# A change to a kernel

A Trainium2 kernel in Tile. Each change is traced through the code before it is run; then its result is given, and at the end why.

## The inputs

From the reference program:

~~~python
D_MODEL = 1024
BATCH = 1
SEQ = 256
DEPTH = 1
DEC_BATCH = 1
DEC_SEQ = 1024
PAST_LEN = 512
GRID_W = 64
D_BRANCH = 512
D_POOL = D_BRANCH
POOL_WINDOWS = (2, 4, 8, 16)
N_POOL_GROUPS = 4
POOL_GROUP = D_POOL // N_POOL_GROUPS
D_SGU = D_BRANCH
N_SGU_GROUPS = 4
SGU_GROUP = D_SGU // N_SGU_GROUPS
CHUNK = 128
D_MLSTM = D_BRANCH
N_MLSTM_HEADS = 4
HEAD_DIM = D_MLSTM // N_MLSTM_HEADS
MLSTM_CHUNK = 64
N_BRANCH = 3
D_FF = 4 * D_MODEL
EPS = 1e-6
IN_WIDTHS = (D_POOL, D_SGU, D_SGU, D_MLSTM, D_MLSTM, D_MLSTM, D_MLSTM, 4 * N_MLSTM_HEADS)
D_IN = D_POOL + 2 * D_SGU + 4 * D_MLSTM + 4 * N_MLSTM_HEADS + N_BRANCH * D_MODEL
kernel_name = "hybrid_pool_sgu_mlstm_diffusion_step"
_drawn_inputs = setup_inputs
def setup_inputs(seed: int = 0) -> dict:
    key = jax.random.key(seed)
    ks = jax.random.split(key, 25)
    f32 = jnp.float32
    H, Dh, D = N_MLSTM_HEADS, HEAD_DIM, D_MODEL
    def nrm(k, shape, s):
        return jax.random.normal(k, shape, f32) * s
    f_bias = 3.0 + 3.0 * jnp.linspace(0.0, 1.0, H, dtype=f32)
    b_i = nrm(ks[12], (DEPTH, 2 * H), 0.1)
    b_f = jnp.tile(f_bias, 2)[None, :] + nrm(ks[13], (DEPTH, 2 * H), 0.1)
    return {
        "x_prompt": nrm(ks[0], (BATCH, SEQ, D), 1.0),
        "x_sample": nrm(ks[1], (DEC_BATCH, DEC_SEQ, D), 1.0),
        "state_C": nrm(ks[2], (DEC_BATCH, DEPTH, 2, H, Dh, Dh), 0.1),
        "state_n": nrm(ks[3], (DEC_BATCH, DEPTH, 2, H, Dh), 0.1),
        "state_m": 1.0 + nrm(ks[4], (DEC_BATCH, DEPTH, 2, H), 0.5),
        "c": nrm(ks[5], (DEC_BATCH, D), 1.0),
        "c_ctx": nrm(ks[6], (D,), 1.0),
        "w_ada": nrm(ks[7], (DEPTH, D, 6 * D), 0.5 * D ** -0.5),
        "b_ada": nrm(ks[8], (DEPTH, 6 * D), 0.01),
        "g_norm1": 1.0 + nrm(ks[9], (DEPTH, D), 0.05),
        "g_norm2": 1.0 + nrm(ks[10], (DEPTH, D), 0.05),
        "w_in": nrm(ks[11], (DEPTH, D, D_IN), D ** -0.5),
        "b_gates": jnp.concatenate([b_i, b_f], axis=-1),
        "w_pool": nrm(ks[14], (DEPTH, N_POOL_GROUPS, POOL_GROUP, POOL_GROUP), POOL_GROUP ** -0.5),
        "pool_scale": 1.0 + nrm(ks[15], (DEPTH, D_POOL), 0.1),
        "g_sgu": 1.0 + nrm(ks[16], (DEPTH, D_SGU), 0.05),
        "w_sgu": nrm(ks[17], (DEPTH, N_SGU_GROUPS, CHUNK, CHUNK), CHUNK ** -0.5),
        "b_sgu": 1.0 + nrm(ks[18], (DEPTH, N_SGU_GROUPS, CHUNK), 0.1),
        "g_mlstm": 1.0 + nrm(ks[19], (DEPTH, D_MLSTM), 0.05),
        "w_branch": nrm(ks[20], (DEPTH, N_BRANCH, D_BRANCH, D), D_BRANCH ** -0.5),
        "w_out": nrm(ks[21], (DEPTH, D, D), D ** -0.5),
        "w_ff1": nrm(ks[22], (DEPTH, D, D_FF), D ** -0.5),
        "w_ff2": nrm(ks[23], (DEPTH, D_FF, D), D_FF ** -0.5),
        "g_final": 1.0 + nrm(ks[24], (D,), 0.05),
    }
def setup_inputs(seed=0):
    import zlib
    import numpy as np
    out = dict(_drawn_inputs(seed))
    spreads = {}
    factors = {'state_C': 5.62,
     'state_n': 8.0,
     'state_m': 8.0,
     'pool_scale': 3.369,
     'g_sgu': 5.996,
     'b_sgu': 3.218,
     'g_mlstm': 23.32,
     'g_norm2': 4.325}
    for name, (base, spread) in spreads.items():
        noise = np.random.default_rng([zlib.crc32(name.encode()), seed]).standard_normal(out[name].shape)
        drawn = base * np.exp(spread * noise) if base else spread * noise
        out[name] = __import__('jax').numpy.asarray(drawn.astype(out[name].dtype))
    for name, factor in factors.items():
        out[name] = (out[name] * factor).astype(out[name].dtype)
    return out
~~~

## The kernel

This version passes the check below. Parts that the changes do not touch are left out, as marked.

~~~python
from contextlib import ExitStack
import concourse.bass as bass
import concourse.tile as tile
from concourse import mybir
from concourse._compat import with_exitstack
F32 = mybir.dt.float32
F32R = mybir.dt.float32r
AF = mybir.ActivationFunctionType
ALU = mybir.AluOpType
PSUM = bass.MemoryType.PSUM
DRAM = bass.MemoryType.DRAM
P = 128
D = 1024
KT = D // P
NSAMP = 1024
T = 1280
NT = T // P
GROUPS = ((0, 512), (512, 512), (1024, 256))
H = 4
EPS = 1e-6
POOL_WINDOWS = (2, 4, 8, 16)
GRID_W = 64
GRID_H = NSAMP // GRID_W
PCW = NSAMP + 256
NFF = 32
NTMP, NRAW, NHL = 5, 2, 3
POOL_LO = (2, 5)
I_XP, I_SU, I_Q, I_K, I_V, I_O, I_BR = 0, 4, 8, 12, 16, 20, 24
C_COND, C_BA, C_G1, C_G2, C_PS, C_GS, C_GM, NCOLS = 0, 16, 32, 40, 48, 52, 56, 60
class Pinned:
    def __init__(self, tc, eng):
        self.tc, self.eng = tc, eng
    def __getattr__(self, op):
        def run(*args, **kw):
            return self.tc.keep_in_program_order(getattr(self.eng, op)(*args, **kw))
        return run
@with_exitstack
def hybrid_step(
    ctx: ExitStack,
    tc: tile.TileContext,
    xs, cols, consts, sel8, w_ada, b_ada, w_in, w_sv, w_gate, bg, m0, w_branch, w_out,
    w_ff1, w_ff2, w_pool, w_sgu, b_sgu, pcnt, state, gfin,
    y_out, st_out, m_out,
):
    nc = tc.nc
    engines = nc.vector, nc.scalar, nc.gpsimd, nc.tensor
    V, A, G, PE = engines
    SP = nc.sync
    cp = ctx.enter_context(tc.tile_pool(name="cp", bufs=1))
    dp = ctx.enter_context(tc.tile_pool(name="dp", bufs=1, space=DRAM))
    pa, pw = ExitStack(), ExitStack()
    sp = pa.enter_context(tc.tile_pool(name="sp", bufs=59))
    wp = pw.enter_context(tc.tile_pool(name="wp", bufs=NRAW))
    tp = pw.enter_context(tc.tile_pool(name="tp", bufs=NTMP))
    pp = pa.enter_context(tc.tile_pool(name="pp", bufs=3, space=PSUM))
    def slot(name, dt=F32R):
        return sp.tile([P, 512], dt, tag="s", name=name)
    def tmp(name, dt=F32):
        return tp.tile([P, 512], dt, tag="t", name=name)
    def ps_mm(name):
        return pp.tile([P, 512], F32, tag="mm", name=name, bufs=3)
    def ps_sd(name):
        return pp.tile([P, 512], F32, tag="sd", name=name, bufs=5)
    def small(shape, name, bufs=4):
        return cp.tile(shape, F32, tag=f"sm{shape[-1]}", name=name, bufs=bufs)
    def fetch_w(src, name):
        raw = wp.tile([P, 1024], F32, tag="raw", name=f"raw_{name}")
        SP.dma_start(raw, src)
        return raw
    def load_w(src, name, raw=None, eng=V):
        raw = fetch_w(src, name) if raw is None else raw
        hi = wp.tile([P, 1024], F32R, tag="hi", name=f"hi_{name}", bufs=NHL)
        lo = wp.tile([P, 1024], F32R, tag="lo", name=f"lo_{name}", bufs=NHL)
        A.copy(hi, raw)
        eng.tensor_tensor(lo, raw, hi.bitcast(F32), ALU.subtract)
        return hi, lo
    def split_pair(name):
        parts = []
        for g in (0, 1):
            hi, lo = slot(f"{name}h{g}"), slot(f"{name}l{g}")
            parts.append((hi, lo))
        c = slot(f"{name}c")
        parts.append((c[:, 0:256], c[:, 256:512]))
        return parts
    def split_part(name, g):
        if g < 2:
            return slot(f"{name}h{g}"), slot(f"{name}l{g}")
        c = slot(f"{name}c")
        return c[:, 0:256], c[:, 256:512]
    def put_split(part, val):
        hi, lo = part
        V.tensor_copy(hi, val)
        V.tensor_tensor(lo, val, hi.bitcast(F32), ALU.subtract)
    def dense(ps, w, acts, g, ks=range(KT)):
        n = GROUPS[g][1]
        whi, wlo = w
        for k in ks:
            ahi, alo = acts[k][g]
            s = slice(k * P, (k + 1) * P)
            PE.matmul(ps[:, :n], whi[:, s], ahi, start=k == 0, stop=False)
            PE.matmul(ps[:, :n], whi[:, s], alo, start=False, stop=False)
            PE.matmul(ps[:, :n], wlo[:, s], ahi, start=False, stop=k == KT - 1)
    def rstd_of(ssq, n, name):
        r = small([P, 16], f"rs_{name}")
        V.tensor_scalar(r[:, :n], ssq, 1.0 / n_of[name[0]], EPS, ALU.mult, ALU.add)
        G.tensor_tensor(r[:, :n], r[:, :n], neghalf[:, :n], ALU.pow)
        return r
    n_of = {"x": D, "f": D, "v": 512, "h": P}
    ccol = cp.tile([P, NCOLS], F32, name="ccol")
    shl = cp.tile([P, KT, 4], F32R, name="shl")
    z = cp.tile([P, 10 * D], F32, name="z")
    cp.tile([P, 24], F32, name="pad1")
    cst = cp.tile([P, 3 * P + 2], F32, name="cst")
# ... lines 114 to 117 left out
    neghalf = cp.tile([P, 16], F32, name="neghalf")
    V.memset(neghalf, -0.5)
    a1 = cp.tile([P, KT, 2], F32, name="a1")
    sh1 = cp.tile([P, KT, 2], F32, name="sh1")
    scr_ya = dp.tile([2, H, P, T], F32, name="scr_ya")
    scr_yb = dp.tile([2, H, P, T], F32, name="scr_yb")
    scr_yc = dp.tile([2, H, P, T], F32, name="scr_yc")
    scr_u = [[dp.tile([P, 512], F32, name=f"scr_u{g}{k}") for k in range(KT)] for g in range(2)]
    scr_mod = dp.tile([2, 4 * D], F32, name="scr_mod")
    xt = [z[:, i * D : (i + 1) * D] for i in range(NT)]
    for i in range(4):
        SP.dma_start(xt[i], xs[i])
    def norm_rows(x, n, name):
        sq = small([P, 2], f"sq_{name}")
        for hf in (0, 1):
            junk = tmp(f"junk_{name}{hf}")
            A.activation(junk, x[:, hf * 512 : hf * 512 + 512], AF.Square, accum_out=sq[:, hf : hf + 1])
        s1 = small([P, 1], f"s1_{name}")
        V.tensor_tensor(s1, sq[:, 0:1], sq[:, 1:2], ALU.add)
        return rstd_of(s1, 1, name)
    def transpose_cols(src, g, k, name):
        ps = ps_sd(f"pt_{name}{g}_{k}")
        for i in range(GROUPS[g][1] // P):
            PE.transpose(ps[:, i * P : (i + 1) * P], src[i][:, k * P : (k + 1) * P], ident)
        return ps
    def modulate_cols(dst, ps, g, k, a, sh, name):
        n, j = GROUPS[g][1], 1 if g == 2 else 0
        val = tmp(f"val_{name}{g}_{k}")
        A.activation(val[:, :n], ps[:, :n], AF.Identity, bias=sh[:, k, j : j + 1], scale=a[:, k, j : j + 1])
        if g < 2:
            A.dma_start(scr_u[g][k], val)
        part = split_part(f"{name}{k}", g)
        put_split(part, val[:, :n])
        dst[k].append(part)
    def scale_row(i):
        r = norm_rows(xt[i], 1, f"x{i}")
        V.tensor_scalar(xt[i], xt[i], r[:, 0:1], None, ALU.mult)
    ada = {}
    for b in (0, 2, 1, 3):
        if b == 1:
            raw_k0 = fetch_w(w_in[I_K], "k0")
        for k in range(KT):
            ada[b, k] = slot(f"wa{b}_{k}", F32)
            SP.dma_start(ada[b, k], w_ada[k * P : (k + 1) * P, b * 512 : (b + 1) * 512])
    raw_v0 = fetch_w(w_in[I_V], "v0")
    for i in range(4, 8):
        SP.dma_start(xt[i], xs[i])
    wg = [slot(f"wg{i}", F32)[:, 0:400].rearrange("p (k c) -> p k c", c=100) for i in range(2)]
    for i in range(2):
        SP.dma_start(wg[i], w_gate[:, 4 * i : 4 * i + 4, :])
    for i in (8, 9):
        SP.dma_start(xt[i], xs[i])
    scond = cp.tile([P, KT, 2], F32, name="scond")
    cview = ccol[:, C_COND : C_COND + 16].rearrange("p (k j) -> p k j", j=2)
    A.activation(scond, cview, AF.Sigmoid)
    V.tensor_tensor(scond, scond, cview, ALU.mult)
    sh0 = cp.tile([P, KT, 4], F32R, name="sh0")
    V.memset(sh0.bitcast(F32), 0.0)
    V.tensor_copy(shl[:, :, 0:2], scond)
    V.tensor_tensor(shl[:, :, 2:4], scond, shl[:, :, 0:2].bitcast(F32), ALU.subtract)
    V.tensor_copy(sh0[:, :, 0:2], scond)
    bav = ccol[:, C_BA : C_BA + 16].unsqueeze(2).to_broadcast([P, 16, 2])
    g1v = ccol[:, C_G1 : C_G1 + 8].unsqueeze(2).to_broadcast([P, 8, 2])
    uT = [[] for _ in range(KT)]
    mrows = [wp.tile([P, 1024], F32, tag=t, name=f"mrow_{t}", bufs=NHL) for t in ("hi", "lo")]
    pms, los = {}, []
    def mod_split(b, ks=range(KT), behind=2):
        if b not in pms:
            pms[b] = ps_sd(f"pm{b}")
        pm = pms[b]
        for k in ks:
            wh, wl = slot(f"wah{b}_{k}"), slot(f"wal{b}_{k}")
            A.copy(wh, ada[b, k])
            (G if k in POOL_LO else V).tensor_tensor(wl, ada[b, k], wh.bitcast(F32), ALU.subtract)
            PE.matmul(pm[0:4, :], shl[:, k, :], wh, start=k == 0, stop=False)
            los.append((k, wl))
            while los and (k == KT - 1 or los[0][0] <= k - behind):
                k2, w2 = los.pop(0)
                PE.matmul(pm[0:4, :], sh0[:, k2, :], w2, start=False, stop=k2 == KT - 1)
    def cols_done(b, pmv):
        half = b % 2
        kk = slice(half * 4, half * 4 + 4)
        dst = sh1 if b < 2 else a1
        V.tensor_tensor(dst[:, kk, :], pmv, bav[:, b * 4 : b * 4 + 4, :], ALU.add)
        if b >= 2:
            V.scalar_tensor_tensor(a1[:, kk, :], a1[:, kk, :], 1.0, g1v[:, kk, :], ALU.add, ALU.mult)
    def mod_cols(b):
        mrow = mrows[b // 2][0:4, 0:512]
        A.copy(mrow, pms[b][0:4, :])
        pmc = ps_mm(f"pmc{b}")
        pmv = pmc[:, 0:8].rearrange("p (c j) -> p c j", j=2)
        for c in range(4):
            PE.matmul(pmv[:, c, :], mrow[:, c * P : (c + 1) * P], cst[0:4, 3 * P : 3 * P + 2], start=True, stop=True)
        cols_done(b, pmv)
    def mod_direct(b):
        pmc = ps_mm(f"pmc{b}")
        pmv = pmc[:, 0:8].rearrange("p (c j) -> p c j", j=2)
        for k in range(KT):
            for c in range(4):
                PE.matmul(
                    pmv[:, c, :], ada[b, k][:, c * P : (c + 1) * P], scond[:, k, :],
                    start=k == 0 and c == 0, stop=k == KT - 1 and c == 3)
        cols_done(b, pmv)
    V, A, G, PE = (Pinned(tc, e) for e in engines)
    u0 = [None] * KT
    def tr(k):
        u0[k] = transpose_cols(xt[0:4], 0, k, "u")
    def mc(k):
        modulate_cols(uT, u0[k], 0, k, a1, sh1, "u")
    for i in range(4):
        scale_row(i)
    mod_direct(0)
    tr(0)
    tr(1)
    tr(2)
    mod_direct(2)
    mod_split(1, (0, 1, 2, 3))
    w_k0 = load_w(None, "k0", raw_k0)
    mc(0)
    ps_k0 = ps_mm("p_k00")
    mod_split(1, (4, 5))
    mc(1)
    tr(3)
    dense(ps_k0, w_k0, uT, 0, (0,))
    mod_split(1, (6, 7))
    mc(2)
    tr(4)
    dense(ps_k0, w_k0, uT, 0, (1,))
    mod_cols(1)
    mod_split(3, (0, 1))
    mc(3)
    tr(5)
    dense(ps_k0, w_k0, uT, 0, (2,))
    mod_split(3, (2, 3))
    tr(6)
    dense(ps_k0, w_k0, uT, 0, (3,))
    mod_split(3, (4, 5))
    w_v0 = load_w(None, "v0", raw_v0)
    mod_split(3, (6, 7))
    ps_v0 = ps_mm("p_v00")
    dense(ps_v0, w_v0, uT, 0, (0, 1, 2))
    mod_cols(3)
    dense(ps_v0, w_v0, uT, 0, (3,))
    scale_row(4)
    for k in (4, 5, 6, 7):
        mc(k)
        if k == 4:
            tr(7)
        if k > 4:
            scale_row(k)
        dense(ps_k0, w_k0, uT, 0, (k,))
        dense(ps_v0, w_v0, uT, 0, (k,))
    begun = {"k0": (w_k0, ps_k0), "v0": (w_v0, ps_v0)}
    V, A, G, PE = engines
    wgh = wp.tile([P, KT, 100], F32R, tag="hi", name="wg_hi", bufs=NHL)
    wgl = wp.tile([P, KT, 100], F32R, tag="lo", name="wg_lo", bufs=NHL)
    for i in range(2):
        ks = slice(4 * i, 4 * i + 4)
        tc.keep_in_program_order(A.copy(wgh[:, ks], wg[i]))
        tc.keep_in_program_order(V.tensor_tensor(wgl[:, ks], wg[i], wgh[:, ks].bitcast(F32), ALU.subtract))
    for g in (1, 2):
        if g == 2:
            scale_row(8)
            scale_row(9)
        t0, n = GROUPS[g]
        for k in range(KT):
            modulate_cols(uT, transpose_cols(xt[t0 // P : (t0 + n) // P], g, k, "u"), g, k, a1, sh1, "u")
    bgt = cp.tile([36, 2], F32, name="bgt")
    m0t = cp.tile([36, 1], F32, name="m0t")
    sel = cp.tile([100, 8], F32, name="sel")
    G.dma_start(bgt, bg)
    G.dma_start(m0t, m0)
    G.dma_start(sel, sel8)
    R36 = 36
    zr = [z[0:R36, i * T : (i + 1) * T] for i in range(6)]
    for g in range(3):
        t0, n = GROUPS[g]
        pg = ps_sd(f"pg{g}")
        for k in range(KT):
            ahi, alo = uT[k][g]
            PE.matmul(pg[0:100, :n], wgh[:, k, :], ahi, start=k == 0, stop=False)
            PE.matmul(pg[0:100, :n], wgh[:, k, :], alo, start=False, stop=False)
            PE.matmul(pg[0:100, :n], wgl[:, k, :], ahi, start=False, stop=k == KT - 1)
        A.activation(zr[0][:, t0 : t0 + n], pg[0:36, :n], AF.Identity, bias=bgt[:, 0:1], scale=1.0)
        V.tensor_copy(zr[1][:, t0 : t0 + n], pg[64:100, :n])
    def chunks(ap):
        return ap.rearrange("p (c t) -> p c t", t=P)
    zi, zf, z2, z3, z4, z5 = zr
    V.tensor_scalar(zf, zf, bgt[:, 1:2], None, ALU.add)
    A.activation(z2, zf, AF.Abs)
    A.activation(z2, z2, AF.Exp, scale=-1.0)
    V.tensor_scalar(z3, z2, 1.0, None, ALU.add)
    A.activation(z4, z3, AF.Ln)
    V.scalar_tensor_tensor(z5, z3, -1.0, z2, ALU.add, ALU.subtract)
    V.reciprocal(z3, z3)
    V.tensor_tensor(z5, z5, z3, ALU.mult)
    V.tensor_tensor(z4, z4, z5, ALU.subtract)
    V.scalar_tensor_tensor(zf, zf, 0.0, z4, ALU.min, ALU.subtract)
    G.memset(z4, 1.0)
    G.memset(chunks(z4)[0:32, :, 0:1], 0.0)
    G.memset(chunks(z4)[32:36, :, 127:128], 0.0)
    rev = slice(None, None, -1)
    V.tensor_tensor_scan(z2[0:32], z4[0:32], zf[0:32], 0.0, ALU.mult, ALU.add)
    V.tensor_tensor_scan(z2[32:36, rev], z4[32:36, rev], zf[32:36, rev], 0.0, ALU.mult, ALU.add)
    for lo_, hi_, smp in ((0, NSAMP, True), (NSAMP, T, False)):
        ini = m0t if smp else None
        V.tensor_tensor_scan(
            z3[0:32, lo_:hi_], zf[0:32, lo_:hi_], zi[0:32, lo_:hi_],
            ini[0:32] if smp else 0.0, ALU.add, ALU.max)
        V.tensor_tensor_scan(
            z3[32:36, lo_:hi_][:, rev], zf[32:36, lo_:hi_][:, rev], zi[32:36, lo_:hi_][:, rev],
            ini[32:36] if smp else 0.0, ALU.add, ALU.max)
    bL = cp.tile([R36, NT], F32, name="bL")
    mnew = cp.tile([R36, NT], F32, name="mnew")
    mprev = cp.tile([R36, NT], F32, name="mprev")
# ... lines 333 to 346 left out
    bm = cp.tile([R36, NT], F32, name="bm")
    V.tensor_tensor(bm, bL, mnew, ALU.subtract)
    dec = cp.tile([R36, NT], F32, name="dec")
    V.tensor_tensor(dec, bm, mprev, ALU.add)
    A.activation(dec, dec, AF.Exp)
    V.tensor_tensor(zi, zi, z2, ALU.subtract)
    V.tensor_tensor(z2, z2, z3, ALU.subtract)
    A.activation(z5, z3, AF.Exp, scale=-1.0)
    V.tensor_tensor(chunks(z4), chunks(zi), bm.unsqueeze(2).to_broadcast([R36, NT, P]), ALU.add)
    A.activation(z4, z4, AF.Exp)
    gcol = cp.tile([P, 3, NT, 8], F32, name="gcol")
# ... lines 358 to 364 left out
    GC, EM, EWS = (gcol[:, i] for i in range(3))
# ... lines 366 to 369 left out
            sel[0:36, :].unsqueeze(2).to_broadcast([R36, 8, NT]), ALU.mult)
    ones36 = tmp("ones36")[0:R36, 0:P]
    V.memset(ones36, 1.0)
    pd = ps_sd("pd")
    PE.matmul(pd[:, 0:160], ones36, dsel.rearrange("p q j c -> p (q j c)"), start=True, stop=True)
    dmb = cp.tile([P, 2, 8, NT], F32, name="dmb")
    V.tensor_copy(dmb.rearrange("p q j c -> p (q j c)"), pd[:, 0:160])
    decb, mpb = dmb[:, 0], dmb[:, 1]
    rhl = []
    for g in range(3):
        t0, n = GROUPS[g]
        r = slot(f"rhl{g}")
        V.memset(r.bitcast(F32), 0.0)
        V.tensor_copy(r[0:36, :n], z2[:, t0 : t0 + n])
        V.tensor_tensor(r[64:100, :n], z2[:, t0 : t0 + n], r[0:36, :n].bitcast(F32), ALU.subtract)
        rhl.append(r)
    selr = cp.tile([100, 8], F32R, name="selr")
    V.tensor_copy(selr, sel)
    macc = []
    def mod_piece(i, raw):
        b, k = i // 8, i % 8
        if k == 0:
            macc[:] = [tmp2(f"acc{b}_{j}") for j in range(2)]
        acc = macc
        SP.dma_start(raw, w_ada[k * P : (k + 1) * P, 2048 + b * 512 : 2048 + (b + 1) * 512])
        for j in range(2):
            if k == 0:
                V.tensor_scalar(acc[j], raw, scond[:, k, j : j + 1], None, ALU.mult)
            else:
                V.scalar_tensor_tensor(acc[j], raw, scond[:, k, j : j + 1], acc[j], ALU.mult, ALU.add)
        if k < 7:
            return
        bt = tmp2(f"bt{b}")[0:1, :]
        G.dma_start(bt, b_ada[0:1, 2048 + b * 512 : 2048 + (b + 1) * 512])
        for j in range(2):
            G.partition_all_reduce(acc[j], acc[j], P, bass.bass_isa.ReduceOp.add)
            G.tensor_tensor(acc[j][0:1, :], acc[j][0:1, :], bt, ALU.add)
            G.dma_start(scr_mod[j : j + 1, b * 512 : (b + 1) * 512], acc[j][0:1, :])
    knat = z[:, 0:1280].rearrange("p (c t) -> p c t", t=P)
    vaug = z[:, 1280:2570].rearrange("p (c t) -> p c t", t=129)
    vs = z[:, 2570:5150].rearrange("p (c d t) -> p c d t", d=2, t=129)
    S = z[:, 5150:7730].rearrange("p (c d t) -> p c d t", d=2, t=129)
    so = z[:, 7730:9010]
    hn2 = [z[:, 9010 + i * 512 : 9522 + i * 512].rearrange("p (c t) -> p c t", t=P) for i in range(2)]
    def proj(idx, name, evict, eng=V):
        w, ps = begun.pop(name, (None, None))
        w = w or load_w(w_in[idx], name, eng=eng)
        for g in range(3):
            if ps is None or g > 0:
                ps = ps_mm(f"p_{name}{g}")
                dense(ps, w, uT, g)
            evict(g, ps)
    def head_proj(h):
        tiles = {}
        kq = slot(f"kq{h}", F32)
        for nm, idx, sc in (("k", I_K, float(P) ** -0.5), ("v", I_V, 1.0), ("q", I_Q, 1.0)):
            lst = tiles[nm] = []
            def ev(g, ps):
                n = GROUPS[g][1]
                if g == 2 and nm != "v":
                    t = kq[:, 0:256] if nm == "k" else kq[:, 256:512]
                else:
                    t = slot(f"{nm}T{h}_{g}", F32)
                A.activation(t[:, :n], ps[:, :n], AF.Copy, scale=sc)
                lst.append(t)
            proj(idx + h, f"{nm}{h}", ev)
        return tiles["k"], tiles["v"], tiles["q"]
    def head(h, kT, vT, qT):
        for g in range(3):
            t0, n = GROUPS[g]
            c0, ncn = t0 // P, n // P
            ps = ps_sd(f"tk{h}_{g}")
            for c in range(ncn):
                PE.transpose(ps[:, c * P : (c + 1) * P], kT[g][:, c * P : (c + 1) * P], ident)
            A.copy(knat[:, c0 : c0 + ncn, :], chunks(ps[:, :n]))
            ps = ps_sd(f"tv{h}_{g}")
            for c in range(ncn):
                PE.transpose(ps[:, c * P : (c + 1) * P], vT[g][:, c * P : (c + 1) * P], ident)
            A.copy(vaug[:, c0 : c0 + ncn, 0:P], chunks(ps[:, :n]))
            for d in range(2):
                e = EWS[:, c0 : c0 + ncn, d * 4 + h].unsqueeze(2).to_broadcast([P, ncn, P])
                V.tensor_tensor(vs[:, c0 : c0 + ncn, d, 0:P], chunks(ps[:, :n]), e, ALU.mult)
        V.memset(vaug[:, :, P : P + 1], 1.0)
        for d in range(2):
            V.tensor_copy(vs[:, :, d, P : P + 1], EWS[:, :, d * 4 + h : d * 4 + h + 1])
        def kv(c, d):
            ps = ps_sd(f"kv{h}_{c}_{d}")
            PE.matmul(ps[:, 0:129], knat[:, c, :], vs[:, c, d, :], start=True, stop=True)
            return ps[:, 0:129]
        def dc(c, d):
            return decb[:, d * 4 + h, c : c + 1]
        SP.dma_start(S[:, 0, 0, :], state[h, :, 0, :])
        SP.dma_start(S[:, 7, 1, :], state[h, :, 1, :])
        for i in range(7):
            for d in range(2):
                c, nx = (i, i + 1) if d == 0 else (7 - i, 6 - i)
                V.scalar_tensor_tensor(S[:, nx, d, :], S[:, c, d, :], dc(c, d), kv(c, d), ALU.mult, ALU.add)
        fin = tmp(f"fin{h}")[:, 0:258].rearrange("p (d t) -> p d t", d=2)
        for d in range(2):
            c, nx = (8, 9) if d == 0 else (9, 8)
            A.copy(S[:, nx, d, :], kv(c, d))
            V.scalar_tensor_tensor(fin[:, d, :], S[:, nx, d, :], dc(nx, d), kv(nx, d), ALU.mult, ALU.add)
        A.dma_start(st_out[h], fin)
        def ev_o(g, ps):
            t0, n = GROUPS[g]
            A.activation(so[:, t0 : t0 + n], ps[:, :n], AF.Sigmoid)
        ssq = small([P, 16], f"ssq{h}")
        for g in range(3):
            t0, n = GROUPS[g]
            c0, ncn = t0 // P, n // P
            hn = hn2[(3 * h + g) % 2]
# ... lines 481 to 485 left out
            for d in range(2):
# ... lines 487 to 494 left out
                V.tensor_tensor(w[:, :n], w[:, :n], st[:, :n], ALU.mult)
                pw.append(w)
                e = tmp(f"e{h}_{g}_{d}")
                for c in range(ncn):
                    s = slice(c * P, (c + 1) * P)
                    A.activation(
                        e[:, s], rb[:, s], AF.Exp, bias=mpb[:, d * 4 + h, c0 + c : c0 + c + 1], scale=1.0)
                V.tensor_tensor(e[:, :n], e[:, :n], qT[g][:, :n], ALU.mult)
                qw.append(e)
            for cl in range(ncn):
                c = c0 + cl
# ... lines 506 to 508 left out
                for d in range(2):
                    inter = not (c == 8 and d == 0) and not (c == 9 and d == 1)
                    PE.matmul(pvv[:, d, :], pw[d][:, s], vaug[:, c, :], start=True, stop=not inter)
                    if inter:
# ... lines 513 to 517 left out
                V.reciprocal(den, den)
                A.activation(hn[:, cl, :], pvv[:, 0, 0:P], AF.Copy, scale=den[:, 0, :])
                V.scalar_tensor_tensor(hn[:, cl, :], pvv[:, 1, 0:P], den[:, 1, :], hn[:, cl, :], ALU.mult, ALU.add)
                A.activation(vs[:, c, 0, 0:P], hn[:, cl, :], AF.Square, accum_out=ssq[:, c : c + 1])
            r = rstd_of(ssq[:, c0 : c0 + ncn], ncn, f"h{h}_{g}")
            if g == 0:
                proj(I_O + h, f"o{h}", ev_o)
            ps = ps_sd(f"th{h}_{g}")
            for cl in range(ncn):
                A.activation(hn[:, cl, :], hn[:, cl, :], AF.Copy, scale=r[:, cl : cl + 1])
                PE.transpose(ps[:, cl * P : (cl + 1) * P], hn[:, cl, :], ident)
            yc = tmp(f"yc{h}_{g}")
# ... lines 530 to 542 left out
    vsq = cp.tile([P, NT, 2], F32, name="vsq")
    for q in range(2):
        wq = [load_w(w_sv[q, hf], f"sv{q}_{hf}", eng=G) for hf in range(2)]
        for i in range(NT):
            g, o = (i * P) // 512, (i * P) % 512
            if q == 0:
                vn.append(slot(f"vn{i}", F32))
            ps = ps_mm(f"sv{q}_{i}")
            for k in range(KT):
                whi, wlo = wq[k // 4]
                s = slice((k % 4) * 256, (k % 4 + 1) * 256)
                uh, ul = uT[k][g]
                PE.matmul(ps[:, :256], uh[:, o : o + P], whi[:, s], start=k == 0, stop=False)
                PE.matmul(ps[:, :256], ul[:, o : o + P], whi[:, s], start=False, stop=False)
                PE.matmul(ps[:, :256], uh[:, o : o + P], wlo[:, s], start=False, stop=k == KT - 1)
            A.copy(vn[i][:, q * 256 : (q + 1) * 256], ps[:, :256])
            A.activation(ps[:, 256:512], ps[:, :256], AF.Square, accum_out=vsq[:, i, q : q + 1])
    vs1 = small([P, 16], "vs1")[:, :NT]
    V.reduce_sum(vs1, vsq, axis=mybir.AxisListType.X)
    r = rstd_of(vs1, NT, "v")
    for i in range(NT):
        V.tensor_scalar(vn[i], vn[i], r[:, i : i + 1], None, ALU.mult)
    def zs(i, n=1):
        return z[:, i * 512 : (i + n) * 512]
# ... lines 567 to 575 left out
    def pool_project(gi):
        def ev_xp(g, ps):
            t = slot(f"xp{gi}_{g}", F32)
            n = GROUPS[g][1]
            A.copy(t[:, :n], ps[:, :n])
            xps[gi].append(t)
        proj(I_XP + gi, f"xp{gi}", ev_xp)
    def pool_window(gi):
        win, xp = POOL_WINDOWS[gi], xps[gi]
# ... lines 585 to 591 left out
        for g in range(2):
            A.copy(A1[:, g * 8 : g * 8 + 8, 8:72], xp[g].rearrange("p (r c) -> p r c", c=64))
        A.copy(E1[:, 8:264], xp[2][:, 0:256])
        def winsum(src, dst, lo_, hi_, at, eng=V):
            w, left, right = 2, 1, 0
            steps = []
            while w <= win:
                steps.append((left, right))
                left = right = w // 2
                w *= 2
            need = []
            a, b = lo_, hi_
            for l, r_ in reversed(steps):
                need.append((a, b, l, r_))
                a, b = a - l, b + r_
            for a, b, l, r_ in reversed(need):
                eng.tensor_tensor(at(dst, a, b), at(src, a - l, b - l), at(src, a + r_, b + r_), ALU.add)
                src, dst = dst, src
            return src
        ca = winsum(A1, A2, 8, 72, lambda t, a, b: t[:, :, a:b], G)
        A.copy(B1[:, 8:24, :], ca[:, :, 8:72])
        rb_ = winsum(B1, B2, 8, 24, lambda t, a, b: t[:, a:b, :])
        V.tensor_tensor(
            rb_[:, 8:24, :], rb_[:, 8:24, :],
            pinv[:, 0:NSAMP].rearrange("p (r c) -> p r c", c=GRID_W), ALU.mult)
        ce = winsum(E1, E2, 8, 264, lambda t, a, b: t[:, a:b], G)
        G.tensor_tensor(ce[:, 8:264], ce[:, 8:264], pinv[:, NSAMP:], ALU.mult)
        for g in range(3):
            n = GROUPS[g][1]
            if g < 2:
                src = rb_[:, 8 + g * 8 : 16 + g * 8, :].rearrange("p r c -> p (r c)")
            else:
                src = ce[:, 8:264]
            (G if g == 2 else V).tensor_tensor(xp[g][:, :n], src, xp[g][:, :n], ALU.subtract)
    def pool_out(gi):
        xp = xps[gi]
        for g in range(3):
            t0, n = GROUPS[g]
            ps = ps_sd(f"pp{gi}_{g}")
            PE.matmul(ps[:, :n], wpt[:, gi, :], xp[g][:, :n], start=True, stop=True)
            part = [tmp(f"ya{gi}_{g}_{i}", F32R)[:, :n] for i in range(2)]
            sc = ccol[:, C_PS + gi : C_PS + gi + 1]
            A.activation(part[0], ps[:, :n], AF.Copy, scale=sc)
            V.scalar_tensor_tensor(part[1], ps[:, :n], sc, part[0].bitcast(F32), ALU.mult, ALU.subtract)
            for i in range(2):
                A.dma_start(scr_ya[i, gi, :, t0 : t0 + n], part[i].bitcast(F32))
    SUMS = {"T1": "B11", "T3": "B12", "T2": "B22", "T4": "B21"}
    def quarter_sums(raw):
        for kk in range(4):
            b11, b21, b12, b22 = raw["B11"][kk], raw["B21"][kk], raw["B12"][kk], raw["B22"][kk]
            if raw is u_raw:
                for t, k, g in ((b11, kk, 0), (b12, kk, 1), (b22, kk + 4, 1), (b21, kk + 4, 0)):
                    SP.dma_start(t, scr_u[g][k])
            for out, x, y in ((b11, b12, b11), (b12, b22, b12), (b22, b22, b11), (b21, b22, b21)):
                V.tensor_tensor(out, x, y, ALU.subtract)
    def split_sum(dst, raw, nm):
        for kk in range(4):
            t = raw[SUMS[nm]][kk]
            if nm == "T2" and kk < 3:
                hi, lo = (six(f"t2{i}{kk}") for i in "hl")
            else:
                hi, lo = slot(f"{nm}h{kk}"), slot(f"{nm}l{kk}")
            A.copy(hi, t)
            V.tensor_tensor(lo, t, hi.bitcast(F32), ALU.subtract)
            dst[nm, kk] = hi, lo
    us = {}
    u_raw = {
        nm: [zs(i) for i in at]
        for nm, at in (("B21", (0, 1, 2, 3)), ("B22", (4, 5, 6, 7)), ("B12", (8, 9, 10, 11)), ("B11", (12, 13, 16, 17)))}
    wst = z[:, 9216:9728].rearrange("p (g c) -> p g c", c=P)
    bst = z[:, 9728:10240].rearrange("p (g c) -> p g c", c=P)
    SP.dma_start(wst, w_sgu)
    SP.dma_start(bst, b_sgu.partition_broadcast(P))
    def spatial(ci, between=None):
        mix = []
        for g in range(3):
            t0, n = GROUPS[g]
            ncn = n // P
            ps = ps_sd(f"mx{ci}_{g}")
# ... lines 671 to 675 left out
            V.scalar_tensor_tensor(
                chunks(mt[:, :n]), chunks(ps[:, :n]), ccol[:, C_GS + ci : C_GS + ci + 1],
                bst[:, ci, :].unsqueeze(1).to_broadcast([P, ncn, P]), ALU.mult, ALU.add)
            mix.append(mt)
        def ev_su(g, ps):
            t0, n = GROUPS[g]
            V.tensor_tensor(mix[g][:, :n], mix[g][:, :n], ps[:, :n], ALU.mult)
            part = split_part(f"yb{ci}", g)
            put_split(part, mix[g][:, :n])
            for i in range(2):
                A.dma_start(scr_yb[i, ci, :, t0 : t0 + n], part[i].bitcast(F32))
        if between:
            between()
        proj(I_SU + ci, f"su{ci}", ev_su)
    pool_project(3)
    pool_project(2)
# ... lines 692 to 705 left out
    def early_sums():
        split_sum(us, u_raw, "T4")
        split_sum(us, u_raw, "T3")
    spatial(3, early_sums)
    pw.close()
    edge = ctx.enter_context(tc.tile_pool(name="edge", bufs=1, side="right"))
    edge.tile([P, 120], F32, name="pad2")
    q1 = ctx.enter_context(tc.tile_pool(name="q1", bufs=1, side="right", reuse_waits="tile"))
    def first4(name, dt=F32R):
        return q1.tile([P, 512], dt, tag="e", name=name, bufs=4)
    def six(name):
        return q1.tile([P, 512], F32R, tag="th", name=name, bufs=6)
    def ring(name, dt=F32R):
        return q1.tile([P, 512], dt, tag="w", name=name, bufs=6)
    def tmp2(name, dt=F32):
        return q1.tile([P, 512], dt, tag="s", name=name, bufs=6)
    def split(raw, name, room=ring):
        hi, lo = room(f"{name}h"), room(f"{name}l")
        A.copy(hi, raw)
        V.tensor_tensor(lo, raw, hi.bitcast(F32), ALU.subtract)
        return hi, lo
    def load_half(src, name):
        raw = first4(f"raw_{name}", F32)
        SP.dma_start(raw, src)
        hi, lo = six(f"hi_{name}"), ring(f"lo_{name}")
        A.copy(hi, raw)
        V.tensor_tensor(lo, raw, hi.bitcast(F32), ALU.subtract)
        return hi, lo
    def product(ps, w, right, ks=range(4), first=True, end=True):
        whi, wlo = w
        for k in ks:
            s = slice(k % 4 * P, k % 4 * P + P)
            ahi, alo = right(k)
            PE.matmul(ps, whi[:, s], ahi, start=first and k == ks[0], stop=False)
            PE.matmul(ps, whi[:, s], alo, start=False, stop=False)
            PE.matmul(ps, wlo[:, s], ahi, start=False, stop=end and k == ks[-1])
    class Pair:
        def __init__(self, name, n, weights, raw, quad, right, context):
            self.name, self.n, self.right_, self.uc = name, n, right, context
            self.a1, self.a2, self.b1, self.b2 = (zs(i) for i in quad)
            self.rooms = {0: (first4,) * 4, 1: (ring, ring, ring, first4)}.get(n, (first4, first4, ring, ring))
            self.raw = []
            for f in range(2):
                r = zs(raw + 2 * f, 2)
                SP.dma_start(r, weights[f])
                self.raw += [r[:, 0:512], r[:, 512:1024]]
        def prod(self, w, nm):
            ps = ps_sd(f"f{nm}_{self.name}")
            product(ps, w, lambda k: self.right_[nm, k])
            return ps
        def context(self, f, w, half, first):
            o = self.pc[:, f * 256 : f * 256 + 256]
            product(o, w, lambda k: self.uc[k], range(half * 4, half * 4 + 4), first=first, end=not first)
            if not first:
                self.context_done(self.hc[:, f * 256 : f * 256 + 256], o)
        def begin(self):
            a11, a12, a21, a22 = self.raw
            self.w11 = split(a11, f"a11_{self.name}", self.rooms[0])
            ps = self.prod(self.w11, "B11")
            A.copy(self.a1, ps)
            A.copy(self.a2, ps)
            self.w12 = split(a12, f"a12_{self.name}", self.rooms[1])
            ps = self.prod(self.w12, "B21")
            V.tensor_tensor(self.a1, self.a1, ps, ALU.add)
            self.done(self.a1)
        def contexts(self):
            a11, a12, a21, a22 = self.raw
            self.pc = ps_mm(f"fc{self.name}")
            self.hc = tmp2(f"hc{self.name}")
            self.context(0, self.w11, 0, True)
            self.context(0, self.w12, 1, False)
            self.context(1, split(a21, f"a21_{self.name}", self.rooms[2]), 0, True)
            self.w22 = split(a22, f"a22_{self.name}", self.rooms[3])
            self.context(1, self.w22, 1, False)
        def rest(self):
            a11, a12, a21, a22 = self.raw
            for out, x, y, op in (
                (a22, a21, a22, ALU.add), (a21, a11, a21, ALU.subtract), (a11, a22, a11, ALU.subtract),
                (a12, a12, a11, ALU.subtract),
            ):
                V.tensor_tensor(out, x, y, op)
            ps = self.prod(self.w22, "T4")
            A.copy(self.b2, ps)
            ps = self.prod(split(a11, f"s2_{self.name}"), "T2")
            V.tensor_tensor(self.a2, self.a2, ps, ALU.add)
# ... lines 791 to 793 left out
            V.tensor_tensor(self.a2, self.a2, ps, ALU.add)
            V.tensor_tensor(self.b2, self.b1, self.b2, ALU.subtract)
            V.tensor_tensor(self.b1, self.b1, ps, ALU.add)
            self.done(self.b2)
# ... lines 798 to 802 left out
    ORDER = (1, 0, 2)
    scr_g = [[dp.tile([P, T], F32, name=f"scr_g{r}_{d}") for d in range(KT)] for r in range(3)]
    class GatePair(Pair):
        def done(self, t):
            A.activation(t, t, AF.Sigmoid)
        def context_done(self, t, ps):
            A.activation(t, ps, AF.Sigmoid)
        def store(self, r, d):
            for f, (t1, t2) in enumerate(((self.a1, self.a2), (self.b1, self.b2))):
                dst = scr_g[r][d + f]
                A.dma_start(dst[:, 0:512], t1)
                A.dma_start(dst[:, 512:1024], t2)
                A.dma_start(dst[:, 1024:1280], self.hc[:, f * 256 : f * 256 + 256])
    for kk in range(4):
        us["B11", kk], us["B21", kk], us["B22", kk] = uT[kk][0], uT[kk + 4][0], uT[kk + 4][1]
    NGP = 3 * KT // 2
    gates = {}
    def gate_pair(n):
        r, d = ORDER[n // 4], n % 4 * 2
        i = I_BR + r * KT + d
        odd = n % 2
        gates[n] = GatePair(
            f"g{n}", n, (w_in[i], w_in[i + 1]), 8 if odd else 0, (4, 5, 6, 7) if odd else (14, 15, 18, 19), us, [uT[k][2] for k in range(KT)])
    gate_pair(0)
    gates[0].begin()
# ... lines 828 to 846 left out
    def mg(d, g):
        n = GROUPS[g][1]
        return z[:, zoff[g] + d * n : zoff[g] + (d + 1) * n]
# ... lines 850 to 880 left out
    def bcast_rows(off, name):
        tl = []
        for j in range(2):
            for hf in range(2):
                t = slot(f"{name}{j}{hf}", F32)
                G.dma_start(t, scr_mod[j : j + 1, off + hf * 512 : off + (hf + 1) * 512].partition_broadcast(P))
                tl.append(t)
        return tl
    gt1 = bcast_rows(0, "gt1")
    def out_weights(g, q):
        return [load_half(w_out[q, i // 2][:, i % 2 * 512 : i % 2 * 512 + 512], f"wo{g}{q}_{i}") for i in range(4)]
# ... lines 892 to 901 left out
    a2 = cp.tile([P, KT, 2], F32, name="a2")
    sh2 = cp.tile([P, KT, 2], F32, name="sh2")
# ... lines 904 to 910 left out
    scr_x = [dp.tile([P, D], F32, name=f"scr_x{i}") for i in range(NT)]
    fsq = cp.tile([P, NT, 4], F32, name="fsq")
    def modulate_ff(g):
        t0, n = GROUPS[g]
        tiles = range(t0 // P, (t0 + n) // P)
# ... lines 916 to 951 left out
        t0, n = GROUPS[g]
# ... lines 953 to 982 left out
    NFP = NFF // 2
    scr_h = [dp.tile([P, 4, 512], F32, name=f"scr_h{fp}") for fp in range(NFP)]
    scr_c = [[dp.tile([P, 4, 512], F32, name=f"scr_c{i}{j}") for j in range(NFP // 4)] for i in range(2)]
    scr_s = [dp.tile([P, 4, 512], F32, name=f"scr_s{fp}") for fp in range(NFP)]
    scr_t = [dp.tile([P, 4, 512], F32, name=f"scr_t{fp}") for fp in range(NFP)]
    class FeedPair(Pair):
        def done(self, t):
            A.activation(t, t, AF.Relu)
            A.activation(t, t, AF.Square)
        def context_done(self, t, ps):
            A.activation(t, ps, AF.Relu)
            A.activation(t, t, AF.Square)
# ... lines 995 to 1012 left out
    def second_sums(fp):
        q = [zs(16 + i) for i in range(4)]
        for r in range(2):
            SP.dma_start(zs(16 + 2 * r, 2), w_ff2[2 * fp + r])
        b11, b12, b21, b22 = q
        for out, x, y in ((b11, b12, b11), (b12, b22, b12), (b22, b22, b11), (b21, b22, b21)):
            G.tensor_tensor(out, x, y, ALU.subtract)
        G.dma_start(scr_t[fp], zs(16, 4).rearrange("p (q c) -> p q c", c=512))
    pairs = {}
    def feed_pair(fp):
        odd = fp % 2
        pairs[fp] = FeedPair(
            f"{fp}", fp, (w_ff1[2 * fp], w_ff1[2 * fp + 1]), 4 if odd else 0, range(8, 12) if odd else range(12, 16), u2s, u2c)
# ... lines 1026 to 1029 left out
    for nm in ("T3", "T2", "T1"):
# ... lines 1031 to 1045 left out
    q2 = pb.enter_context(tc.tile_pool(name="q2", bufs=1, reuse_waits="tile"))
    p2 = pb.enter_context(tc.tile_pool(name="p2", bufs=8, space=PSUM, reuse_waits="tile"))
    gt2 = []
    for j in range(2):
        for hf in range(2):
            t = q2.tile([P, 512], F32, name=f"gt2{j}{hf}")
            G.dma_start(t, scr_mod[j : j + 1, 3 * D + hf * 512 : 3 * D + (hf + 1) * 512].partition_broadcast(P))
            gt2.append(t)
    gf = [q2.tile([P, 512], F32, name=f"gf{hf}") for hf in range(2)]
# ... lines 1055 to 1057 left out
    acc = {nm: [q2.tile([P, 512], F32, name=f"acc{nm}{j}") for j in range(5)] for nm in "UW"}
    PRODUCTS = {
# ... lines 1060 to 1062 left out
    FREE = (0, 2, 16, 18, 12, 14, 4, 6, 8, 10)
    def split2(raw, room):
        hi, lo = room("h"), room("l")
        A.copy(hi, raw)
        V.tensor_tensor(lo, raw, hi.bitcast(F32), ALU.subtract)
        return hi, lo
    def right(src, i, fp):
        if n_ == 0 and fp < len(FREE):
            raw = zs(FREE[fp])
        else:
            raw = q2.tile([P, 512], F32, tag="raw", name=f"r{i}_{fp}r", bufs=3)
        SP.dma_start(raw, src)
        def room(x):
            if n_ == 0 and fp < 3:
                return (first4 if fp < 1 else six)(f"r{i}_{fp}{x}")
            return q2.tile([P, 512], F32R, tag=f"r{x}", name=f"r{i}_{fp}{x}", bufs=NFP)
        return split2(raw, room)
    def left(src, i, fp):
        raw = zs(FREE[fp] + 1) if n_ == 0 and fp < len(FREE) else first4(f"l{i}_{fp}r", F32)
        SP.dma_start(raw, src)
        def room(x):
            if n_ == 0 and fp < 3:
                return (first4, six, ring)[fp](f"l{i}_{fp}{x}")
            return (six if x == "h" else ring)(f"l{i}_{fp}{x}")
        return split2(raw, room)
    def left_context(part, at, i, j):
        if n_ == 0 and j < 2:
            raw = q2.tile([P, 512], F32, tag="raw", name=f"c{i}_{j}r", bufs=3)
        else:
            raw = tmp2(f"c{i}_{j}r")
        SP.dma_start(raw, scr_c[part][j][:, at, :])
        return split2(raw, lambda x: q2.tile([P, 512], F32R, tag=f"c{x}", name=f"c{i}_{j}{x}", bufs=4))
    def gated_add(t, tok, hf):
        gt = gt2[(2 if tok >= 8 else 0) + hf]
        xs_ = xt[tok][:, hf * 512 : hf * 512 + 512]
        V.tensor_tensor(t, t, gt, ALU.mult)
        V.tensor_tensor(xs_, xs_, t, ALU.add)
    def first_half(tok):
        x0 = xt[tok][:, 0:512]
        A.activation(tmp2(f"junk_y{tok}0"), x0, AF.Square, accum_out=fsq[:, tok, 0:1])
        V.tensor_scalar(fsq[:, tok, 2:3], fsq[:, tok, 0:1], 1.0 / D, EPS, ALU.mult, ALU.add)
        V.tensor_tensor(x0, x0, gf[0], ALU.mult)
    def finish_rows(tok, last):
        x0, x1 = xt[tok][:, 0:512], xt[tok][:, 512:1024]
        A.activation(tmp2(f"junk_y{tok}1"), x1, AF.Square, accum_out=fsq[:, tok, 1:2])
        r = small([P, 16], f"rs_y{tok}")[:, 0:1]
        V.scalar_tensor_tensor(r, fsq[:, tok, 1:2], 1.0 / D, fsq[:, tok, 2:3], ALU.mult, ALU.add)
        G.tensor_tensor(r, r, neghalf[:, 0:1], ALU.pow)
        A.activation(x0, x0, AF.Copy, scale=r)
        out = SP if last else G
        out.dma_start(y_out[tok][:, 0:512], x0)
        V.scalar_tensor_tensor(x1, x1, r, gf[1], ALU.mult, ALU.mult)
        out.dma_start(y_out[tok][:, 512:1024], x1)
    def evict(i, j, ps):
        U, W = acc["U"][j], acc["W"][j]
        if i == 1:
            A.copy(U, ps)
        elif i == 2:
            t = tmp2(f"c11_{j}")
            V.tensor_tensor(t, U, ps, ALU.add)
            gated_add(t, R1[j], 0)
            first_half(R1[j])
        elif i == 6:
            V.tensor_tensor(U, U, ps, ALU.add)
        elif i == 7:
            V.tensor_tensor(W, U, ps, ALU.add)
        elif i == 4:
            t = tmp2(f"c21_{j}")
            V.tensor_tensor(t, W, ps, ALU.subtract)
            gated_add(t, R2[j], 0)
            first_half(R2[j])
        elif i == 5:
            V.tensor_tensor(U, U, ps, ALU.add)
            V.tensor_tensor(W, W, ps, ALU.add)
            gated_add(W, R2[j], 1)
            finish_rows(R2[j], False)
            gated_add(U, R1[j], 1)
        else:
            t = tmp2(f"c12_{j}")
            V.tensor_tensor(t, ps, gt2[(2 if R1[j] >= 8 else 0) + 1], ALU.mult)
            x1 = xt[R1[j]][:, 512:1024]
            V.tensor_tensor(x1, x1, t, ALU.add)
            finish_rows(R1[j], True)
    for n_, i in enumerate((1, 2, 6, 7, 4, 5, 3)):
        scr, at, part, cols_ = PRODUCTS[i]
        banks = [p2.tile([P, 512], F32, tag="b", name=f"w{i}_{j}", bufs=8) for j in range(5)]
        rt = []
        def times(j, fp, lhs, o):
            (h_, l_), (rh, rl) = lhs, rt[fp]
            s = slice(o, o + P)
            PE.matmul(banks[j], h_[:, s], rh, start=fp == 0, stop=False)
            PE.matmul(banks[j], l_[:, s], rh, start=False, stop=False)
            PE.matmul(banks[j], h_[:, s], rl, start=False, stop=fp == NFP - 1)
        lc = []
        def context_rows(j):
            for fp in range(4 * j, 4 * j + 4):
                times(4, fp, lc[j], fp % 4 * P)
# ... lines 1160 to 1178 left out
def _layout(inputs):
# ... lines 1180 to 1183 left out
    def col(v, n):
        return v.reshape(n, P).T
# ... lines 1186 to 1193 left out
    a["consts"] = np.concatenate(
        [
# ... lines 1196 to 1198 left out
            np.tile(np.eye(2, dtype=np.float32), (64, 1)),
# ... lines 1200 to 1232 left out
    def inv(n, win):
        t = np.arange(n)
        cnt = np.clip(t + win - win // 2, 0, n) - np.clip(t - win // 2, 0, n)
        return (np.float32(1.0) / cnt.astype(np.float32)).astype(np.float32)
# ... lines 1237 to 1242 left out
_INS = [
# ... lines 1244 to 1246 left out
_OUTS = [((NT, P, D), "y"), ((H, P, 2, 129), "st"), ((2, 4, 1), "m")]
def kernel(**inputs):
# ... lines 1249 to 1254 left out
    for name in _INS:
        arrays[f"in_{name}"] = a[name]
        args.append(nc.dram_tensor(f"in_{name}", a[name].shape, mybir.dt.from_np(a[name].dtype), kind="ExternalInput").ap())
    for shape, name in _OUTS:
        args.append(nc.dram_tensor(f"out_{name}", shape, F32, kind="ExternalOutput").ap())
# ... lines 1260 to 1269 left out
~~~

## The check

Each version is built for the chip and then run in the instruction-level simulator with its race detector on. The run must end, and the outputs must be finite and agree with the reference within bounds. A version can fail by a data race, a semaphore race, a deadlock, NaN or inf, wrong values, a read of memory that it has not written, or a refusal by the build. The simulator fills memory that was never written with NaN and refuses most reads of bytes that still belong to an earlier tile. Tile gives a tile its slot at its first write; tiles of one tag take their slots in the order in which the code first writes them, while other ready work may be reordered; a deadlock over slots is found when the kernel is built.

## Change 1, to the kernel above

~~~diff
--- before.py
+++ after.py
@@ -219,11 +219,12 @@
                     start=k == 0 and c == 0, stop=k == KT - 1 and c == 3)
         cols_done(b, pmv)
     V, A, G, PE = (Pinned(tc, e) for e in engines)
-    u0 = [None] * KT
-    def tr(k):
-        u0[k] = transpose_cols(xt[0:4], 0, k, "u")
-    def mc(k):
-        modulate_cols(uT, u0[k], 0, k, a1, sh1, "u")
+    u0 = {}
+    def tr(k, g=0):
+        t0, n = GROUPS[g]
+        u0[g, k] = transpose_cols(xt[t0 // P : (t0 + n) // P], g, k, "u")
+    def mc(k, g=0):
+        modulate_cols(uT, u0[g, k], g, k, a1, sh1, "u")
     for i in range(4):
         scale_row(i)
     mod_direct(0)
@@ -267,21 +268,29 @@
             scale_row(k)
         dense(ps_k0, w_k0, uT, 0, (k,))
         dense(ps_v0, w_v0, uT, 0, (k,))
-    begun = {"k0": (w_k0, ps_k0), "v0": (w_v0, ps_v0)}
-    V, A, G, PE = engines
+    begun = {"k0": (w_k0, [ps_k0]), "v0": (w_v0, [ps_v0])}
+    for g in (1, 2):
+        if g == 2:
+            scale_row(8)
+            scale_row(9)
+        for k in range(4):
+            tr(k, g)
+        ps1 = [ps_mm(f"p_{nm}{g}") for nm in ("k0", "v0")]
+        for k in range(KT):
+            mc(k, g)
+            if k < 4:
+                tr(k + 4, g)
+            for (w, pss), ps in zip(begun.values(), ps1):
+                dense(ps, w, uT, g, (k,))
+                if k == 0:
+                    pss.append(ps)
     wgh = wp.tile([P, KT, 100], F32R, tag="hi", name="wg_hi", bufs=NHL)
     wgl = wp.tile([P, KT, 100], F32R, tag="lo", name="wg_lo", bufs=NHL)
     for i in range(2):
         ks = slice(4 * i, 4 * i + 4)
-        tc.keep_in_program_order(A.copy(wgh[:, ks], wg[i]))
-        tc.keep_in_program_order(V.tensor_tensor(wgl[:, ks], wg[i], wgh[:, ks].bitcast(F32), ALU.subtract))
-    for g in (1, 2):
-        if g == 2:
-            scale_row(8)
-            scale_row(9)
-        t0, n = GROUPS[g]
-        for k in range(KT):
-            modulate_cols(uT, transpose_cols(xt[t0 // P : (t0 + n) // P], g, k, "u"), g, k, a1, sh1, "u")
+        A.copy(wgh[:, ks], wg[i])
+        V.tensor_tensor(wgl[:, ks], wg[i], wgh[:, ks].bitcast(F32), ALU.subtract)
+    V, A, G, PE = engines
     bgt = cp.tile([36, 2], F32, name="bgt")
     m0t = cp.tile([36, 1], F32, name="m0t")
     sel = cp.tile([100, 8], F32, name="sel")
@@ -412,10 +421,12 @@
     so = z[:, 7730:9010]
     hn2 = [z[:, 9010 + i * 512 : 9522 + i * 512].rearrange("p (c t) -> p c t", t=P) for i in range(2)]
     def proj(idx, name, evict, eng=V):
-        w, ps = begun.pop(name, (None, None))
+        w, started = begun.pop(name, (None, []))
         w = w or load_w(w_in[idx], name, eng=eng)
         for g in range(3):
-            if ps is None or g > 0:
+            if g < len(started):
+                ps = started[g]
+            else:
                 ps = ps_mm(f"p_{name}{g}")
                 dense(ps, w, uT, g)
             evict(g, ps)
~~~

### Trace

1. The diff, hunk by hunk.
 - Hunk 1: `u0` becomes a dict keyed by `(g, k)`. `tr` and `mc` take a group, with default 0. They touch the PSUM tag `sd`, tag `t` (`val_`) and slot tag `s`.
 - Hunk 2a: `begun` now holds a list of PSUM tiles per name. Groups 1 and 2 get a pinned loop with row scaling, four transposes ahead, two new `ps_mm` tiles per group and dense products for `k0` and `v0`.
 - Hunk 2b: the copies of `wg` into `wgh`/`wgl` move behind that loop (tags `hi`, `lo`, readers of two `s` slots). The unpinned group loop goes, and `V, A, G, PE = engines` moves down.
 - Hunk 3: `proj` takes `started`, evicts `started[g]` where it exists, and otherwise computes.

2. Names and indices in hunk 1. `tr(0)` gives `g=0`, `t0=0`, `n=512`, so it reads `xt[0:4]` as before and stores `u0[0, 0]`. `mc(0)` reads `u0[0, 0]`. For `g=2` the slice is `xt[8:10]`, two transposes into 256 columns, and `modulate_cols` reads `ps[:, :256]`. Every `mc(k, g)` follows its `tr(k, g)`: k 0..3 come from the first loop, and k 4..7 from `tr(k + 4, g)` at trip k-4. `dst[k].append(part)` appends in group order, so `uT[k][1]` exists when `dense(ps, w, uT, 1, (k,))` reads `acts[k][g]`. No bad index is found.

3. Row scaling. Group 1 reads `xt[4:8]`. `scale_row(4)` comes before the earlier k loop, and `scale_row(5..7)` run inside it at k = 5, 6, 7. Rows 8 and 9 are scaled at the start of `g == 2`, before `tr(k, 2)`. All values are ready in code order, and the tile history orders PE after V.

4. The `sd` tag, 5 buffers. Before group 1 the last `sd` tiles are `pt_u0_4..7`, read by `mc(4..7)`; `pm1` and `pm3` are done after `mod_cols(1)` and `mod_cols(3)`. In group 1 four tiles are written. `mc(0, 1)` frees one and `tr(4, 1)` takes the fifth. The live count is at most 5, and each wait is on a `modulate_cols` read that stands earlier in the pinned order. For group 2, `tr(0..3, 2)` wait for `mc(.., 1)`, all of them earlier. This closes on `A.activation(val[:, :n], ps[:, :n], ...)`, the only reader of each.

5. Accumulation groups. Does interleaving `p_k01` and `p_v01` disturb the written bits? The Trainium skill's PSUM page says that a starting matmul clears bits over the 2 KiB bank in the quadrants it writes. Each `[P, 512]` F32 tile is one full bank, so two open groups in two banks do not meet. `start=k == 0` and `stop=k == KT - 1` use the real k, so values would be right if both had banks.

6. The `mm` tag: are there banks for them? `ps_mm` has `bufs=3`, `ps_sd` has `bufs=5`, together the 8 banks. First writes in code order: `pmc0`, `pmc2`, `p_k00`, `pmc1`, `p_v00`, `pmc3`, and now `p_k01`, `p_v01`, `p_k02`, `p_v02`. The `pmc` tiles are read out by `cols_done` at once. `p_k00` and `p_v00` are read only by `evict(g, ps)` in `proj`, so they stay live. At `mod_cols(3)` the three slots hold `p_k00`, `p_v00`, `pmc3`. `pmc3` is released after `cols_done(3, ...)`.

7. Group 1, trip k = 0. `ps1 = [ps_mm(...) for nm in ("k0", "v0")]` claims nothing yet. `mc(0, 1)`, `tr(4, 1)`, then `dense(p_k01, w_k0, uT, 1, (0,))` writes first and takes the slot of `pmc3`. Now `p_k00`, `p_v00`, `p_k01` hold all three. Next `dense(p_v01, w_v0, uT, 1, (0,))` needs a fourth slot.

8. Who can release one?
 - `p_k00`: its reader is `A.activation(t[:, :n], ps[:, :n], AF.Copy, scale=sc)` in `head_proj(0)`, through `proj` and `evict(0, started[0])`.
 - `p_v00`: the same, later still.
 - `p_k01`: also `proj`, and it is incomplete until k = 7 besides.
 The printed code has no other reader; `begun.pop` is the only way to those tiles.

9. Could the eviction be moved ahead of the loop, since by then `A` is unpinned? Its input `p_k00` is complete after `dense(ps_k0, w_k0, uT, 0, (7,))`, so data alone permits it. Its output is `t = slot(f"kT0_0", F32)`, tag `s`. Tiles of one tag are first written in code order, so `kT0_0` must follow the parts of `uT` for groups 1 and 2, which `split_part` takes from the same tag.

10. Do those parts depend on the blocked matmul? `mc(5, 1)` needs `u0[1, 5]`, from `tr(5, 1)`, issued at trip k = 1. `PE` is `Pinned`, so `tr(5, 1)` stands behind trip 0's `dense(p_v01, ...)`. The part `u5h1` therefore cannot be written before `p_v01` has a slot. The cycle is: `p_v01` first write -> release of `p_k00` (or of another) -> eviction into `kT0_0` -> first write of `u5h1` -> `tr(5, 1)` -> `p_v01` first write. All links are printed lines.

11. Did the old code escape it? It held only `p_k00` and `p_v00`, two of three, and the next `mm` tile `p_k01` came in `proj` after `evict(0, ps)`, with a slot free. The new loop wants six live tiles (`p_k00..02`, `p_v00..02`) from three slots.

12. Remaining places.
 - Tags `hi`/`lo`: three slots each, with `mrow`, `k0`, `v0`. `mrow_hi` is last read in `mod_cols(1)` and `mrow_lo` in `mod_cols(3)`, so `wg_hi` and `wg_lo` find a slot.
 - Tag `s`: `wg0`, `wg1` now live through the loop beside 40 `uT` tiles, 42 of 59 once the `ada` tiles and their splits are dead.
 - `proj` for other names: `started` is `[]`, so every group goes through `ps_mm` and `dense`.

13. Weighing. Indices, bits, `sd` and `s` all close. The `mm` tag does not: the fourth live tile has no slot and its only releases depend on work pinned behind it, on every schedule. The forecast is a deadlock over PSUM slots found when the kernel is built, at the first matmul into `p_v01`.

Verdict before the run: it deadlocks (chance of passing: 3 in 100).

### Result

The version deadlocked.

~~~text
DeadlockException: Deadlock detected!
Tile raw_k1_1654 (needed by I-1655, InstDMACopy from kernel.py::68) is waiting for a slot of tag 'raw' of pool 'wp' (bufs=2); all of that tag's slots are held by raw_o0_1386, raw_q0_1114.
Tile p_v01_640 (needed by I-656, InstMatmult from kernel.py::35) is waiting for a slot of tag 'mm' of pool 'pp' (bufs=3); all of that tag's slots are held by p_k00_357, p_k01_639, p_v00_497.
If the tiles on a line above must be live at the same time, raise bufs= for their tag or give some of them another tag.
  line 1271, in kernel: with tile.TileContext(nc, schedule_with_timeline_sim=True) as tc:
~~~

## Why change 1 failed

Another version passed the same check. Against the failing version:

~~~diff
--- before.py
+++ after.py
@@ -268,22 +268,36 @@
             scale_row(k)
         dense(ps_k0, w_k0, uT, 0, (k,))
         dense(ps_v0, w_v0, uT, 0, (k,))
-    begun = {"k0": (w_k0, [ps_k0]), "v0": (w_v0, [ps_v0])}
+    begun = {"k0": (w_k0, []), "v0": (w_v0, [])}
+    kq0 = slot("kq0", F32)
+    def evict_kqv(nm, h, g, ps, kq):
+        n = GROUPS[g][1]
+        if g == 2 and nm != "v":
+            t = kq[:, 0:256] if nm == "k" else kq[:, 256:512]
+        else:
+            t = slot(f"{nm}T{h}_{g}", F32)
+        A.activation(t[:, :n], ps[:, :n], AF.Copy, scale=float(P) ** -0.5 if nm == "k" else 1.0)
+        return t
     for g in (1, 2):
         if g == 2:
             scale_row(8)
             scale_row(9)
         for k in range(4):
             tr(k, g)
-        ps1 = [ps_mm(f"p_{nm}{g}") for nm in ("k0", "v0")]
+        mc(0, g)
+        mc(1, g)
+        begun["k0"][1].append(evict_kqv("k", 0, g - 1, ps_k0, kq0))
+        begun["v0"][1].append(evict_kqv("v", 0, g - 1, ps_v0, kq0))
+        ps_k0, ps_v0 = ps_mm(f"p_k0{g}"), ps_mm(f"p_v0{g}")
         for k in range(KT):
-            mc(k, g)
             if k < 4:
                 tr(k + 4, g)
-            for (w, pss), ps in zip(begun.values(), ps1):
-                dense(ps, w, uT, g, (k,))
-                if k == 0:
-                    pss.append(ps)
+            if k < 6:
+                mc(k + 2, g)
+            dense(ps_k0, w_k0, uT, g, (k,))
+            dense(ps_v0, w_v0, uT, g, (k,))
+    begun["k0"][1].append(evict_kqv("k", 0, 2, ps_k0, kq0))
+    begun["v0"][1].append(evict_kqv("v", 0, 2, ps_v0, kq0))
     wgh = wp.tile([P, KT, 100], F32R, tag="hi", name="wg_hi", bufs=NHL)
     wgl = wp.tile([P, KT, 100], F32R, tag="lo", name="wg_lo", bufs=NHL)
     for i in range(2):
@@ -421,29 +435,20 @@
     so = z[:, 7730:9010]
     hn2 = [z[:, 9010 + i * 512 : 9522 + i * 512].rearrange("p (c t) -> p c t", t=P) for i in range(2)]
     def proj(idx, name, evict, eng=V):
-        w, started = begun.pop(name, (None, []))
-        w = w or load_w(w_in[idx], name, eng=eng)
+        w = load_w(w_in[idx], name, eng=eng)
         for g in range(3):
-            if g < len(started):
-                ps = started[g]
-            else:
-                ps = ps_mm(f"p_{name}{g}")
-                dense(ps, w, uT, g)
+            ps = ps_mm(f"p_{name}{g}")
+            dense(ps, w, uT, g)
             evict(g, ps)
     def head_proj(h):
         tiles = {}
-        kq = slot(f"kq{h}", F32)
-        for nm, idx, sc in (("k", I_K, float(P) ** -0.5), ("v", I_V, 1.0), ("q", I_Q, 1.0)):
+        kq = kq0 if h == 0 else slot(f"kq{h}", F32)
+        for nm, idx in (("k", I_K), ("v", I_V), ("q", I_Q)):
+            if f"{nm}{h}" in begun:
+                tiles[nm] = begun[f"{nm}{h}"][1]
+                continue
             lst = tiles[nm] = []
-            def ev(g, ps):
-                n = GROUPS[g][1]
-                if g == 2 and nm != "v":
-                    t = kq[:, 0:256] if nm == "k" else kq[:, 256:512]
-                else:
-                    t = slot(f"{nm}T{h}_{g}", F32)
-                A.activation(t[:, :n], ps[:, :n], AF.Copy, scale=sc)
-                lst.append(t)
-            proj(idx + h, f"{nm}{h}", ev)
+            proj(idx + h, f"{nm}{h}", lambda g, ps: lst.append(evict_kqv(nm, h, g, ps, kq)))
         return tiles["k"], tiles["v"], tiles["q"]
     def head(h, kT, vT, qT):
         for g in range(3):
~~~

The fault is slot exhaustion in tag `mm`, which has `bufs=3`. The only reader of `p_k00` and `p_v00` is `evict(g, ps)` inside `proj`, reached from `head_proj(0)` long after the new loop.

The loop opens `ps1` for both names before either is evicted. `dense` into `p_k01` takes the third slot, and `p_v01` finds `p_k00_357, p_k01_639, p_v00_497` holding all three. All six products would be live at once.

The eviction cannot run early. It writes `kT0_0` of tag `s`, whose first write must follow the later `uT` parts of that tag. Those parts need `tr(5, 1)`, which the pinned `PE` order puts behind the blocked matmul. The rule (first writes within a tag follow code order) is stated with the check; the holders come from the message. The `raw_k1` line is likely a consequence: `raw_q0` and `raw_o0` wait behind the same jam.

The repair calls `evict_kqv("k", 0, g - 1, ...)` and its `v0` twin before the next `ps_mm` pair, with a last pair after the loop, so at most two such products are live. `head_proj` takes the finished tiles from `begun`. This cures the cycle. In the original kernel, `evict(0, ps)` preceded the first write of `p_k01`.

On a chip. The build stops while the instructions are being ordered, so no program exists and nothing reaches a chip.

The trace in hindsight. The forecast was right. Steps 7 to 10 decided it: three holders, no reader before `proj`, and the eviction's `s` tile behind `tr(5, 1)`. The message names exactly the waiter `p_v01` and the three holders of step 7.

Recounted: six products against three slots; 40 `uT` tiles plus two `wg` tiles make 42 of 59. The trace did not mention the `raw` wait. The failing build settles nothing about step 5; the passing version also interleaves two open groups in separate banks, and it passed in the simulator. No second fault was named, and the verdict did not rest on left-out lines.

To carry over. When matmuls are hoisted ahead of the code that evicts their results, count the live PSUM tiles per tag against `bufs`. Then check whether the evictions can run early, given the pinned engine order and the first-write order of the tag they write into.
